# A change to a kernel

A Trainium2 kernel in Tile for eight cores. Each change is traced through the code before it is run; then its result is given, and at the end why.

## The inputs

From the reference program:

~~~python
D_MODEL = 1024
BATCH = 1
SEQ = 1024
DEPTH = 1
ATTN_HEADS = 8
HEAD_DIM = 64
ATTN_WIDTH = ATTN_HEADS * HEAD_DIM
CONV_WIDTH = D_MODEL - ATTN_WIDTH
CONV_KERNEL = 31
D_FF = 2816
FFN_KERNEL = 3
BLOCK_Q = 128
IN_WIDTH = 3 * ATTN_WIDTH + 2 * CONV_WIDTH
EPS = 1e-6
kernel_name = "hybrid_stickbreak_conformer_convffn"
_drawn_inputs = setup_float32
def setup_float32(seed: int = 0) -> dict:
    key = jax.random.key(0)
    ks = jax.random.split(key, 16)
    f32 = jnp.float32
    out_scale = (2.0 * DEPTH) ** -0.5
    def nrm(k, shape, s):
        return jax.random.normal(k, shape, f32) * s
    return {
        "x": jax.random.normal(ks[0], (BATCH, SEQ, D_MODEL), f32),
        "norm1_g": 1.0 + nrm(ks[1], (DEPTH, D_MODEL), 0.02),
        "w_in": nrm(ks[2], (DEPTH, D_MODEL, IN_WIDTH), D_MODEL ** -0.5),
        "q_norm_g": 1.0 + nrm(ks[3], (DEPTH, HEAD_DIM), 0.02),
        "k_norm_g": 1.0 + nrm(ks[4], (DEPTH, HEAD_DIM), 0.02),
        "conv_dw_w": nrm(ks[5], (DEPTH, CONV_KERNEL, CONV_WIDTH), CONV_KERNEL ** -0.5),
        "conv_dw_b": nrm(ks[6], (DEPTH, CONV_WIDTH), 0.01),
        "conv_ln_g": 1.0 + nrm(ks[7], (DEPTH, CONV_WIDTH), 0.02),
        "conv_ln_b": nrm(ks[8], (DEPTH, CONV_WIDTH), 0.01),
        "w_out": nrm(ks[9], (DEPTH, D_MODEL, D_MODEL), D_MODEL ** -0.5 * out_scale),
        "norm2_g": 1.0 + nrm(ks[10], (DEPTH, D_MODEL), 0.02),
        "w_up": nrm(ks[11], (DEPTH, D_MODEL, 2 * D_FF), D_MODEL ** -0.5),
        "ffn_dw_w": nrm(ks[12], (DEPTH, FFN_KERNEL, D_FF), FFN_KERNEL ** -0.5),
        "ffn_dw_b": nrm(ks[13], (DEPTH, D_FF), 0.01),
        "w_down": nrm(ks[14], (DEPTH, D_FF, D_MODEL), D_FF ** -0.5 * out_scale),
    }
def setup_float32(seed=0):
    import zlib
    import numpy as np
    out = dict(_drawn_inputs(seed))
    spreads = {}
    factors = {'norm1_g': 5.309,
     'q_norm_g': 8.0,
     'k_norm_g': 8.0,
     'conv_dw_b': 8.0,
     'conv_ln_g': 22.666,
     'conv_ln_b': 46.503,
     'norm2_g': 5.506,
     'ffn_dw_b': 32.201}
    for name, (base, spread) in spreads.items():
        noise = np.random.default_rng([zlib.crc32(name.encode()), seed]).standard_normal(out[name].shape)
        drawn = base * np.exp(spread * noise) if base else spread * noise
        out[name] = __import__('jax').numpy.asarray(drawn.astype(out[name].dtype))
    for name, factor in factors.items():
        out[name] = (out[name] * factor).astype(out[name].dtype)
    return out
def setup_inputs():
    return {k: jnp.asarray(v).astype(jnp.bfloat16) for k, v in setup_float32(0).items()}
~~~

## The kernel

This version passes the check below. Lines that stand in the diff are not repeated here, as marked.

~~~python
from contextlib import ExitStack
import numpy as np
import ml_dtypes
from concourse import mybir, bass
from concourse.libnrt import get_dma_mask_from_physical, logical_to_physical_core_id, CoreAddress
BF = mybir.dt.bfloat16
F32 = mybir.dt.float32
I32 = mybir.dt.int32
ALU = mybir.AluOpType
ACTF = mybir.ActivationFunctionType
ET = mybir.EngineType
GROUPS = [list(range(8))]
EPS = 1e-6
S = 1024
D = 1024
DFF = 2816
NF = DFF // 128
DEPTH = 3
T = 130
def input_shard_spec():
    return {"conv_dw_w": (None, None, ("core_a", "core_b", "hbm")),
            "conv_dw_b": (None, ("core_a", "core_b", "hbm"))}
def _constants():
    eye = np.eye(128, dtype=np.float32)
    t = np.arange(128)
    neg = np.where(t[None, :] >= t[:, None], -1e30, 0.0).astype(np.float32)
    m512 = np.full((128, 128), 1.0 / 512, np.float32)
    m1024 = np.full((128, 128), 1.0 / 1024, np.float32)
    i2 = np.concatenate([np.eye(64), np.eye(64)], 0).astype(np.float32)
    half = np.stack([t < 64, t >= 64], 1).astype(np.float32) / 64.0
    return np.concatenate([eye, half, neg, i2, m512, m1024], 1).astype(ml_dtypes.bfloat16)
def kernel(tc, ins, outs):
    nc = tc.nc
    out = outs[0]
    x = ins["x"]
    pid = nc.sync.partition_id()
    cdram = nc.inline_tensor(_constants(), name="ktable")
    fl = np.ones((8, 128), np.float32)
    fl[0] = 0.0
    fdram = nc.inline_tensor(fl, name="kflag")
    def after(a, b):
# ... lines 42 to 47 stand in the diff
        e1 = e1s.enter_context(tc.sbuf_pool(name="e1", bufs=1))
        def mm_bank(shape, dt=F32):
            return ps.tile(shape, dt, tag="mm", bufs=3, name="mmb")
        def rsqrt(eng, y, v, tmp):
            eng.tensor_scalar(y.bitcast(I32), v.bitcast(I32), -0.5, float(0x5F3759DF), ALU.mult, ALU.add)
            for _ in range(2):
# ... lines 54 to 77 stand in the diff
                            in_=ins["conv_dw_b"][:, :].unsqueeze(1).to_broadcast([1, 2, 64]))
# ... lines 79 to 87 stand in the diff
        ident = cst[:, 0:128]
        halfm = cst[:, 128:130]
        negm = cst[:, 130:258]
        i2 = cst[:, 258:322]
        m512 = cst[:, 322:450]
        m1024 = cst[:, 450:578]
        flag = sb.tile([128, 1], F32, name="flag")
        nc.sync.dma_start(out=flag[:], in_=fdram[bass.ds(pid, 1), :].rearrange("a p -> p a"))
        xo = sb.tile([128, 1024], BF, name="xo")
        nc.sync.dma_start(out=xo[:], in_=x[0, bass.ds(pid * 128, 128), :])
        xh = sb.tile([2, 1024], BF, name="xh")
        nc.sync.dma_start(out=xh[:], in_=x[0, bass.ds(((pid + 7) % 8) * 128 + 126, 2), :])
        bulk = []
        def bulk_load(o, i):
            b = nc.sync.dma_start(out=o, in_=i)
            if len(bulk) >= DEPTH:
                after(b, bulk[-DEPTH])
            bulk.append(b)
        wo = sb.tile([128, 2, 4, 1024], BF, name="wo")
        for hh in (1, 0):
            w_out_v = ins["w_out"][0, hh * 512:hh * 512 + 512, :].rearrange("(p a) n -> p a n", a=4)
            for b in range(2):
                bulk_load(wo[:, hh, 2 * b:2 * b + 2], w_out_v[:, 2 * b:2 * b + 2])
        wu = []
        w_up_v = ins["w_up"][0].rearrange("(k p) n -> p k n", p=128)
        w_dn_v = ins["w_down"][0].rearrange("(f p) n -> p f n", p=128)
        def load_up(pool, g):
            wg_ = pool.tile([128, 8, 256], BF, name=f"wug{g}")
            wv_ = pool.tile([128, 8, 256], BF, name=f"wuv{g}")
            bulk_load(wg_[:], w_up_v[:, :, g * 256:g * 256 + 256])
            bulk_load(wv_[:], w_up_v[:, :, DFF + g * 256:DFF + g * 256 + 256])
            wu.append((wg_, wv_))
# ... lines 120 to 143 stand in the diff
            nc.vector.tensor_copy(pcol2[:], pp2[:])
            nc.vector.tensor_scalar(gqk[0:64], pcol2[0:64, 0:1], 0.125, None, ALU.mult)
            nc.vector.tensor_copy(gqk[64:128], pcol2[64:128, 0:1])
            cw = pcol2[:, 2:33]
            nc.gpsimd.tensor_copy(wtab[0:64, :, 0], cw[0:64, 0:31:2])
            nc.gpsimd.tensor_copy(wtab[0:64, 1:16, 1], cw[0:64, 1:31:2])
            nc.gpsimd.tensor_copy(wtab[64:128, 0:15, 0], cw[64:128, 1:31:2])
            nc.gpsimd.tensor_copy(wtab[64:128, :, 1], cw[64:128, 0:31:2])
            nc.gpsimd.tensor_tensor(
# ... lines 153 to 160 stand in the diff
        rs = sb.tile([128, 8, 3], F32, name="rs")
        rt = sb.tile([128, 8, 3], F32, name="rt")
        rsb = sb.tile([128, 8, 3], BF, name="rsb")
# ... lines 164 to 266 stand in the diff
                z = ps.tile([128, 512], F32, tag="z", bufs=3, name="z")
                nc.tensor.matmul(z[:, 0:w], lhsT=qT[h][:, (i % 4) * 128:(i % 4) * 128 + 128], rhs=kT[c][:, 0:w],
                                 start=True, stop=(c != h))
# ... lines 270 to 388 stand in the diff
            nc.tensor.matmul(po[c][:, 0:n], lhsT=acts[f][:], rhs=wd[o // 512][:, f, o % 512:o % 512 + n],
                             start=(f == 0), stop=False)
        def resid(c):
            o, n = PIECES[c]
            for d in range(n // 128):
                nc.tensor.matmul(po[c][:, d * 128:d * 128 + 128], lhsT=x2b[:, o // 128 + d, 2:T], rhs=ident,
                                 start=False, stop=(d == n // 128 - 1))
        with tc.collective(replica_groups=GROUPS, shared_outs=[e[:] for e in ev], sems=5,
                           alternate_barrier_sems=True) as cc:
            def finish(c):
                o, n = PIECES[c]
                nc.scalar.copy(so[c][:, 0:n // 2], po[c][:, 0:n // 2])
                nc.vector.tensor_copy(so[c][:, n // 2:n], po[c][:, n // 2:n])
                for arm in tc.SwitchCoreId([ET.Pool], n=512):
                    r = arm.logical % 8
                    me = arm.pa
                    node = arm.logical // 128
                    first = (arm.logical - r) % 128
                    tgt = logical_to_physical_core_id(first, node)
                    ta = CoreAddress.from_physical(tgt)
                    cc.remote_dma(ev[c][:, r, :], so[c][:], remote_sem=cc.sems[2 + c], pid=ta.pnc, routing_id=ta.rid,
                                  dma_engine_mask=get_dma_mask_from_physical(me.phys, tgt))
                    if r == 0:
                        tot = 0
                        for q in range(8):
                            src = logical_to_physical_core_id(first + q, node)
# ... lines 415 to 442 stand in the diff
                resid(c)
                finish(c)
~~~

## The check

Each version is built for the chip and then run in the instruction-level simulator with its race detector on. The run must end, and the outputs must be finite and agree with the reference within bounds. A version can fail by a data race, a semaphore race, a deadlock, NaN or inf, wrong values, a read of memory that it has not written, or a refusal by the build. The simulator fills memory that was never written with NaN and refuses most reads of bytes that still belong to an earlier tile. Tile gives a tile its slot at its first write; tiles of one tag take their slots in the order in which the code first writes them, while other ready work may be reordered; a deadlock over slots is found when the kernel is built. The race detector takes semaphore waits and drains, with what follows from them, as order. Queue order serves between TensorE's matmuls and transposes, except in the row-tile case below; on another engine it does not order a compute instruction's write after an earlier compute instruction's read, whatever the distance. It also counts as data races, when nothing orders them, two engines on one PSUM bank and 32-partition quadrant, reads included; two matmuls from different row tiles of one tiling mode into one bank and quadrant; and two Pool instructions in which different Q7 cores both read or both write the same 16 partitions, the cores being counted from each operand's start partition. A wait on an engine's compute instruction covers its earlier compute instructions. Most reads of SBUF or PSUM bytes last written under another tensor's name are refused, padding included.

## Change 1, to the kernel above

~~~diff
--- before.py
+++ after.py
@@ -42,6 +42,7 @@
         tc.add_manual_dep(a.ins, b.ins.name,
                           mybir.DependencyInfo(mybir.DependencyClass.Sync, mybir.DependencyReason.DATA),
                           reason="order")
+    msched = ExitStack()
     with tc.sbuf_pool(name="sb", bufs=1) as sb, tc.psum_pool(name="ps", bufs=1) as ps, ExitStack() as stk:
         e0s, e1s, e2s = ExitStack(), ExitStack(), ExitStack()
         e0 = e0s.enter_context(tc.sbuf_pool(name="e0", bufs=1))
@@ -54,24 +55,34 @@
                 eng.scalar_tensor_tensor(tmp, y, -0.5, y, ALU.mult, ALU.mult)
                 eng.tensor_tensor(tmp, tmp, v, ALU.mult)
                 eng.scalar_tensor_tensor(y, tmp, 1.5, y, ALU.add, ALU.mult)
+        msched.enter_context(tc.manual_schedule())
         cst = sb.tile([128, 578], BF, name="cst")
         xs = [e1.tile([128, 1024], BF, name=f"xs{i}") for i in range(8)]
-        wi = e1.tile([128, 8, 5, 64], BF, name="wi")
-        w_in_v = ins["w_in"][0].rearrange("(k p) (s c) -> p k s c", p=128, s=5)
-        par = sb.tile([104, 128], BF, name="par")
+        wi = e1.tile([128, 40, 64], BF, name="wi")
+        w_in_v = ins["w_in"][0].rearrange("(p k) (s c) -> p (k s) c", p=128, s=5)
+        par = sb.tile([96, 128], BF, name="par")
         par2 = sb.tile([34, 128], BF, name="par2")
+        wtab = sb.tile([128, 16, 2], F32, name="wtab")
+        cph = e0.tile([128, 15 + 512], BF, name="cph")
+        snd_a = sb.tile([64, 8, T], BF, name="snd_a")
+        snd_c = sb.tile([64, 8, T], BF, name="snd_c")
+        warm = sb.tile([128, 512], BF, name="warm")
+        nc.vector.memset(warm[:], 0.0)
+        tiny = sb.tile([128, 2], F32, name="tiny")
+        nc.scalar.activation(tiny[:, 0:1], warm[:, 0:1], ACTF.Sigmoid)
         def load_x(eng, i):
             eng.dma_start(out=xs[i][:], in_=x[0, i * 128:(i + 1) * 128, :])
+        load_x(nc.sync, 0)
         nc.scalar.dma_start(out=cst[:], in_=cdram[:, :])
-        load_x(nc.sync, 0)
-        nc.scalar.dma_start(out=par[0:8, :], in_=ins["norm1_g"][0].rearrange("(a b) -> a b", b=128))
         load_x(nc.sync, 1)
+        g1b = sb.tile([128, 8], BF, name="g1b")
+        nc.scalar.dma_start(out=g1b[:], in_=ins["norm1_g"][0].rearrange("(p k) -> p k", k=8))
+        load_x(nc.sync, 2)
         nc.scalar.dma_start(out=par2[0:1, 0:64], in_=ins["q_norm_g"][:, :])
-        for k in range(8):
-            nc.sync.dma_start(out=wi[:, k], in_=w_in_v[:, k, :, bass.ds(pid * 64, 64)])
-            if k in (1, 4):
-                load_x(nc.scalar, 2 + (k > 1))
+        load_x(nc.sync, 3)
         nc.scalar.dma_start(out=par2[0:1, 64:128], in_=ins["k_norm_g"][:, :])
+        for k in range(0, 40, 20):
+            nc.sync.dma_start(out=wi[:, k:k + 20], in_=w_in_v[:, k:k + 20, bass.ds(pid * 64, 64)])
         for i in range(4, 8):
             load_x(nc.sync, i)
         nc.gpsimd.dma_start(out=par2[1:2, :].rearrange("a (h c) -> a h c", h=2),
@@ -79,9 +90,13 @@
         nc.gpsimd.dma_start(out=par2[2:33, :].rearrange("a (h c) -> a h c", h=2),
                             in_=ins["conv_dw_w"][0].unsqueeze(1).to_broadcast([31, 2, 64]))
         nc.gpsimd.dma_start(out=par2[33:34, :], in_=ins["norm2_g"][0:1, 0:128])
-        nc.gpsimd.dma_start(out=par[8:16, :], in_=ins["norm2_g"][0].rearrange("(a b) -> a b", b=128))
-        nc.gpsimd.dma_start(out=par[16:82, :], in_=ins["ffn_dw_w"][0].rearrange("k (a b) -> (k a) b", b=128))
-        nc.gpsimd.dma_start(out=par[82:104, :], in_=ins["ffn_dw_b"][0].rearrange("(a b) -> a b", b=128))
+        nc.gpsimd.memset(wtab[:], 0.0)
+        nc.gpsimd.memset(cph[:, 0:15], 0.0)
+        nc.gpsimd.memset(snd_a[:, 0, 0:2], 0.0)
+        nc.gpsimd.memset(snd_c[:, 0, 0:2], 0.0)
+        nc.gpsimd.dma_start(out=par[0:8, :], in_=ins["norm2_g"][0].rearrange("(a b) -> a b", b=128))
+        nc.gpsimd.dma_start(out=par[8:74, :], in_=ins["ffn_dw_w"][0].rearrange("k (a b) -> (k a) b", b=128))
+        nc.gpsimd.dma_start(out=par[74:96, :], in_=ins["ffn_dw_b"][0].rearrange("(a b) -> a b", b=128))
         lnp = sb.tile([128, 2, 4], BF, name="lnp")
         nc.gpsimd.dma_start(out=lnp[:, 0], in_=ins["conv_ln_g"][0].rearrange("(p a) -> p a", a=4))
         nc.gpsimd.dma_start(out=lnp[:, 1], in_=ins["conv_ln_b"][0].rearrange("(p a) -> p a", a=4))
@@ -120,24 +135,20 @@
         for g in range(10):
             load_up(sb, g)
         wg = e0.tile([128, 8, 320], BF, name="wg")
-        pcol = sb.tile([128, 104], F32, name="pcol")
+        pcol = sb.tile([128, 96], F32, name="pcol")
         pcol2 = sb.tile([128, 34], F32, name="pcol2")
         gqk = sb.tile([128, 1], F32, name="gqk")
         g1c = sb.tile([128, 8], F32, name="g1c")
-        wtab = sb.tile([128, 16, 2], F32, name="wtab")
         cmat = e0.tile([128, 32, 64], BF, name="cmat")
-        nc.gpsimd.memset(wtab[:], 0.0)
-        g2 = pcol[:, 8:16]
-        fw = pcol[:, 16:82].rearrange("p (k f) -> p k f", k=3)
-        fb = pcol[:, 82:104]
+        g2 = pcol[:, 0:8]
+        fw = pcol[:, 8:74].rearrange("p (k f) -> p k f", k=3)
+        fb = pcol[:, 74:96]
         cb = pcol2[:, 1:2]
-        def fold_g1():
-            pg = mm_bank([128, 8], BF)
-            nc.tensor.transpose(pg[:], par[0:8, :], ident[0:8, 0:8])
-            nc.vector.tensor_copy(g1c[:], pg[:])
+        def fold():
+            nc.vector.tensor_copy(g1c[:], g1b[:])
             for k in range(8):
-                eng = nc.vector if k % 2 == 0 else nc.gpsimd
-                eng.tensor_scalar(wg[:, k, :], wi[:, k].rearrange("p s c -> p (s c)"), g1c[:, k:k + 1], None, ALU.mult)
+                eng = nc.gpsimd if k in (3, 7) else nc.vector
+                eng.tensor_scalar(wg[:, k, :], wi[:, 5 * k:5 * k + 5].rearrange("p s c -> p (s c)"), g1c[:, k:k + 1], None, ALU.mult)
         def conv_params():
             pp2 = mm_bank([128, 34], BF)
             nc.tensor.transpose(pp2[:], par2[:], ident[0:34, 0:34])
@@ -153,8 +164,8 @@
                 cmat[:], i2.unsqueeze(1).to_broadcast([128, 32, 64]),
                 wtab[:].rearrange("p a b -> p (a b)").unsqueeze(2).to_broadcast([128, 32, 64]), ALU.mult)
         def late_params():
-            pp = mm_bank([128, 104], BF)
-            nc.tensor.transpose(pp[:], par[:], ident[0:104, 0:104])
+            pp = mm_bank([128, 96], BF)
+            nc.tensor.transpose(pp[:], par[:], ident[0:96, 0:96])
             nc.vector.tensor_copy(pcol[:], pp[:])
         ss = sb.tile([128, 8], F32, name="ss")
         ms = sb.tile([128, 8, 3], F32, name="ms")
@@ -164,103 +175,89 @@
         xT = [e0.tile([128, 8, 512], BF, name=f"xT{h}") for h in range(2)]
         qT = [e0.tile([64, 512], BF, name=f"qT{h}") for h in range(2)]
         kT = [e0.tile([64, 512], BF, name=f"kT{h}") for h in range(2)]
-        V = [e0.tile([128, 64], BF, name=f"V{i}") for i in range(8)]
-        cph = e0.tile([128, 15 + 512], BF, name="cph")
-        nc.gpsimd.memset(cph[:, 0:15], 0.0)
+        V = e0.tile([128, 8, 64], BF, name="V")
+        def warm_up(n):
+            for _ in range(n):
+                pw = ps.tile([128, 512], F32, tag="z", bufs=3, name="pw")
+                nc.tensor.matmul(pw[:], lhsT=warm[:, 0:128], rhs=warm[:], start=True, stop=True)
         def load_tile(i):
             h = i // 4
-            pt = mm_bank([128, 8, 128], BF)
+            pt = ps.tile([128, 8, 128], BF, tag="wt", bufs=2, name="ptx")
             for k in range(8):
-                nc.tensor.transpose(pt[:, k, :], xs[i][:, k * 128:(k + 1) * 128], ident)
-            dst = xT[h][:, :, (i % 4) * 128:(i % 4) * 128 + 128]
+                nc.tensor.transpose(pt[:, k, :], xs[i][:, k::8], ident)
+            nc.vector.tensor_copy(xT[h][:, :, (i % 4) * 128:(i % 4) * 128 + 128], pt[:])
+        def square_sum(i):
             junk = e1.tile([128, 1024], BF, tag="junk", bufs=2, name="junk")
-            if i % 2 == 0:
-                nc.vector.tensor_copy(dst, pt[:])
-                nc.scalar.activation(junk[:], xs[i][:], ACTF.Square, accum_out=ss[:, i:i + 1])
-            else:
-                nc.scalar.copy(dst, pt[:])
-                nc.vector.scalar_tensor_tensor(junk[:], xs[i][:], 1.0, xs[i][:], ALU.mult, ALU.mult,
-                                               accum_out=ss[:, i:i + 1])
-        def proj_qk(h):
+            nc.scalar.activation(junk[:], xs[i][:], ACTF.Square, accum_out=ss[:, i:i + 1])
+        pq, pm, pv, prr, pab = {}, {}, {}, {}, {}
+        def qk_mm(h, j0, j1):
+            if j0 == 0:
+                pq[h] = mm_bank([128, 512])
+            for k in range(8):
+                nc.tensor.matmul(pq[h][:, j0 * 128:j1 * 128], lhsT=wg[:, k, 0:128],
+                                 rhs=xT[h][:, k, j0 * 128:j1 * 128], start=(k == 0), stop=(k == 7))
+        def means(h):
             c = slice(h * 4, h * 4 + 4)
             nc.vector.tensor_scalar(ms[:, c, 2], ss[:, c], 1.0 / D, EPS, ALU.mult, ALU.add)
-            pq = mm_bank([128, 512])
-            for k in range(8):
-                nc.tensor.matmul(pq[:], lhsT=wg[:, k, 0:128], rhs=xT[h][:, k, :], start=(k == 0), stop=(k == 7))
+        def qk_square(h):
             sq = e0.tile([128, 512], BF, tag="sq", bufs=1, name="sq")
-            nc.scalar.activation(sq[:], pq[:], ACTF.Square)
-            pm = mm_bank([128, 4, 2])
+            nc.scalar.activation(sq[:], pq[h][:], ACTF.Square)
+            pm[h] = ps.tile([128, 4, 2], F32, tag="z", bufs=3, name="pm")
             for j in range(4):
-                nc.tensor.matmul(pm[:, j, :], lhsT=sq[:, j * 128:(j + 1) * 128], rhs=halfm, start=True, stop=True)
-            nc.vector.scalar_tensor_tensor(ms[:, c, 0:2], ms[:, c, 2:3].to_broadcast([128, 4, 2]), EPS, pm[:],
+                nc.tensor.matmul(pm[h][:, j, :], lhsT=sq[:, j * 128:(j + 1) * 128], rhs=halfm, start=True, stop=True)
+        def qk_norm(h):
+            c = slice(h * 4, h * 4 + 4)
+            nc.vector.scalar_tensor_tensor(ms[:, c, 0:2], ms[:, c, 2:3].to_broadcast([128, 4, 2]), EPS, pm[h][:],
                                            ALU.mult, ALU.add)
             rsqrt(nc.vector, rs[:, c, :], ms[:, c, :], rt[:, c, :])
             nc.vector.tensor_copy(rsb[:, c, :], rs[:, c, :])
-            prr = mm_bank([128, 512])
+        def qk_spread(h):
+            prr[h] = ps.tile([128, 512], F32, tag="z", bufs=3, name="prr")
             for w in range(2):
                 for j in range(4):
-                    nc.tensor.matmul(prr[w * 64:w * 64 + 64, j * 128:(j + 1) * 128],
+                    nc.tensor.matmul(prr[h][w * 64:w * 64 + 64, j * 128:(j + 1) * 128],
                                      lhsT=rsb[:, h * 4 + j, w:w + 1].to_broadcast([128, 64]),
                                      rhs=ident, start=True, stop=True)
+        def qk_scale(h):
             rr = e0.tile([128, 512], F32, tag="rr", bufs=2, name="rr")
-            nc.scalar.activation(rr[:], prr[:], ACTF.Copy, scale=gqk[:, 0:1])
-            nc.vector.tensor_tensor(qT[h][:], pq[0:64], rr[0:64], ALU.mult)
-            nc.vector.tensor_tensor(kT[h][:], pq[64:128], rr[64:128], ALU.mult)
-        def proj_v(h):
-            pv = mm_bank([128, 4, 64])
+            nc.scalar.activation(rr[:], prr[h][:], ACTF.Copy, scale=gqk[:, 0:1])
+            nc.vector.tensor_tensor(qT[h][:], pq[h][0:64], rr[0:64], ALU.mult)
+            nc.vector.tensor_tensor(kT[h][:], pq[h][64:128], rr[64:128], ALU.mult)
+        def v_mm(h):
+            pv[h] = mm_bank([128, 4, 64])
             for j in range(4):
                 for k in range(8):
-                    nc.tensor.matmul(pv[:, j, :], lhsT=xT[h][:, k, j * 128:(j + 1) * 128], rhs=wg[:, k, 128:192],
+                    nc.tensor.matmul(pv[h][:, j, :], lhsT=xT[h][:, k, j * 128:(j + 1) * 128], rhs=wg[:, k, 128:192],
                                      start=(k == 0), stop=(k == 7))
-            for j in range(4):
-                i = h * 4 + j
-                nc.vector.tensor_scalar(V[i][:], pv[:, j, :], rs[:, i, 2:3], None, ALU.mult)
-        def proj_ab(h):
-            prb = mm_bank([128, 512])
+        def v_scale(h):
+            nc.vector.tensor_tensor(V[:, h * 4:h * 4 + 4, :], pv[h][:],
+                                    rs[:, h * 4:h * 4 + 4, 2:3].to_broadcast([128, 4, 64]), ALU.mult)
+        def glu_mm(h):
+            prb = ps.tile([128, 512], F32, tag="z", bufs=3, name="prb")
             for j in range(4):
                 i = h * 4 + j
                 nc.tensor.matmul(prb[:, j * 128:(j + 1) * 128], lhsT=rsb[:, i, 2:3].to_broadcast([128, 128]),
                                  rhs=ident, start=True, stop=True)
             rb = e0.tile([128, 512], F32, tag="rr", bufs=2, name="rb")
             nc.scalar.copy(rb[:], prb[:])
-            pab = mm_bank([128, 512])
+            pab[h] = mm_bank([128, 512])
             for k in range(8):
-                nc.tensor.matmul(pab[:], lhsT=wg[:, k, 192:320], rhs=xT[h][:, k, :], start=(k == 0), stop=(k == 7))
+                nc.tensor.matmul(pab[h][:], lhsT=wg[:, k, 192:320], rhs=xT[h][:, k, :], start=(k == 0), stop=(k == 7))
+            prr[h] = rb
+        def glu(h):
             ab = e0.tile([128, 512], BF, tag="ab", bufs=2, name="ab")
-            nc.vector.tensor_tensor(ab[:], pab[:], rb[:], ALU.mult)
+            nc.vector.tensor_tensor(ab[:], pab[h][:], prr[h][:], ALU.mult)
             sg = e0.tile([64, 512], BF, tag="sg", bufs=2, name="sg")
             nc.scalar.activation(sg[:], ab[64:128, :], ACTF.Sigmoid)
             for p in range(2):
                 nc.gpsimd.tensor_tensor(cph[p * 64:p * 64 + 64, 15 + h * 256:15 + h * 256 + 256],
                                         ab[0:64, p::2], sg[:, p::2], ALU.mult)
-        snd_a = sb.tile([64, 8, T], BF, name="snd_a")
-        snd_c = sb.tile([64, 8, T], BF, name="snd_c")
-        nc.gpsimd.memset(snd_a[:, 0, 0:2], 0.0)
-        nc.gpsimd.memset(snd_c[:, 0, 0:2], 0.0)
         rca = sb.tile([128, 4, T], BF, name="rca")
         rcc = sb.tile([128, 4, T], BF, name="rcc")
-        for i in range(2):
-            load_tile(i)
-        fold_g1()
-        for i in range(2, 4):
-            load_tile(i)
-        conv_params()
-        proj_qk(0)
-        proj_v(0)
-        for i in range(4, 8):
-            load_tile(i)
-        e1s.close()
-        e2 = e2s.enter_context(tc.sbuf_pool(name="e2", bufs=1))
-        NP = 3
-        Pt = [e2.tile([128, 1028], F32, name=f"Pt{i}") for i in range(NP)]
-        for p_ in Pt:
-            nc.gpsimd.memset(p_[:, 0:1], 1.0)
-        count = [0]
-        def attend(i):
+        st = {}
+        def att_z(i):
             W = 128 * (i + 1)
             h = i // 4
-            P = Pt[count[0] % NP]
-            count[0] += 1
             keep = e2.tile([128, 1024], F32, tag="keep", bufs=2, name="keep")
             for c in range(h + 1):
                 w = min(512, W - c * 512)
@@ -270,119 +267,215 @@
                 if c == h:
                     nc.tensor.matmul(z[:, w - 128:w], lhsT=ident, rhs=negm, start=False, stop=True)
                 nc.scalar.activation(keep[:, c * 512:c * 512 + w], z[:, 0:w], ACTF.Sigmoid, scale=-1.0)
-            kr = keep[:, 0:W][:, ::-1]
+            st[i] = keep
+        def att_scan(i, eng):
+            W = 128 * (i + 1)
+            P = Pt[len(order) % NP]
+            order.append(i)
+            kr = st[i][:, 0:W][:, ::-1]
             nc.vector.tensor_tensor_scan(P[:, 1:W + 1], kr, kr, 1.0, ALU.mult, ALU.bypass)
             wt = e2.tile([128, 1024], BF, tag="wt", bufs=2, name="wt")
-            eng = nc.gpsimd
             eng.tensor_tensor(wt[:, 0:W], P[:, 0:W][:, ::-1], P[:, 1:W + 1][:, ::-1], ALU.subtract)
+            st[i] = wt
+        def att_turn(i):
             pt = ps.tile([128, 8, 128], BF, tag="wt", bufs=2, name="ptw")
             for j in range(i + 1):
-                nc.tensor.transpose(pt[:, j, :], wt[:, j * 128:(j + 1) * 128], ident)
+                nc.tensor.transpose(pt[:, j, :], st[i][:, j * 128:(j + 1) * 128], ident)
             WT = e2.tile([128, 8, 128], BF, tag="WT", bufs=2, name="WT")
             nc.scalar.copy(WT[:, 0:i + 1, :], pt[:, 0:i + 1, :])
-            po = mm_bank([64, 128])
+            st[i] = WT
+        def att_av(i):
+            pa = mm_bank([64, 128])
             for j in range(i + 1):
-                nc.tensor.matmul(po[:], lhsT=V[j][:], rhs=WT[:, j, :], start=(j == 0), stop=(j == i))
-            nc.vector.tensor_copy(snd_a[:, i, 2:T], po[:])
+                nc.tensor.matmul(pa[:], lhsT=V[:, j, :], rhs=st[i][:, j, :], start=(j == 0), stop=(j == i))
+            nc.scalar.copy(snd_a[:, i, 2:T], pa[:])
             if i < 7:
-                nc.vector.tensor_copy(snd_a[:, i + 1, 0:2], po[:, 126:128])
-        attend(2)
-        proj_qk(1)
-        proj_v(1)
-        attend(3)
-        proj_ab(0)
-        proj_ab(1)
-        attend(7)
-        pc = mm_bank([128, 512])
-        for m in range(16):
-            nc.tensor.matmul(pc[:], lhsT=cmat[:, 2 * m:2 * m + 2, :].rearrange("p a b -> p (a b)"),
-                             rhs=cph[:, m:m + 512], start=(m == 0), stop=(m == 15))
-        for q in range(2):
-            nc.scalar.activation(snd_c[:, :, 2 + q:T:2], pc[q * 64:q * 64 + 64, :].rearrange("p (a b) -> p a b", a=8),
-                                 ACTF.Identity, bias=cb[q * 64:q * 64 + 64])
-        nc.gpsimd.tensor_copy(snd_c[:, 1:8, 0:2], snd_c[:, 0:7, 128:130])
-        with tc.collective(replica_groups=GROUPS, shared_outs=[rcc[:]], sems=1) as cc:
-            inc = cc.remote_dma_broadcast_einops(rcc[:], snd_c[:], remote_sem=cc.sems[0],
-                                                 rearrange="R (p a) S f -> S (R p) a f", sizes=dict(a=4))
-            cc.wait_inc(cc.sems[0], inc, acquire=[rcc[:]])
-        attend(6)
-        attend(5)
+                nc.scalar.copy(snd_a[:, i + 1, 0:2], pa[:, 126:128])
+        def conv():
+            pc = mm_bank([128, 512])
+            for m in range(16):
+                nc.tensor.matmul(pc[:], lhsT=cmat[:, 2 * m:2 * m + 2, :].rearrange("p a b -> p (a b)"),
+                                 rhs=cph[:, m:m + 512], start=(m == 0), stop=(m == 15))
+            for q in range(2):
+                nc.scalar.activation(snd_c[:, :, 2 + q:T:2],
+                                     pc[q * 64:q * 64 + 64, :].rearrange("p (a b) -> p a b", a=8),
+                                     ACTF.Identity, bias=cb[q * 64:q * 64 + 64])
+            nc.gpsimd.tensor_copy(snd_c[:, 1:8, 0:2], snd_c[:, 0:7, 128:130])
+        def exchange(dst, src):
+            with tc.collective(replica_groups=GROUPS, shared_outs=[dst[:]], sems=1) as cc:
+                inc = cc.remote_dma_broadcast_einops(dst[:], src[:], remote_sem=cc.sems[0],
+                                                     rearrange="R (p a) S f -> S (R p) a f", sizes=dict(a=4))
+                cc.wait_inc(cc.sems[0], inc, acquire=[dst[:]])
+        lnf = sb.tile([128, 2, 4], F32, name="lnf")
+        xc = sb.tile([128, 4, T], BF, name="xc")
+        xq = sb.tile([128, 4, T], BF, name="xq")
+        lv = sb.tile([128, 3, T], F32, name="lv")
+        mixc = sb.tile([128, 4, T], BF, name="mixc")
+        def ln_stats():
+            pmu = mm_bank([128, T])
+            for a in range(4):
+                nc.tensor.matmul(pmu[:], lhsT=m512, rhs=rcc[:, a, :], start=(a == 0), stop=(a == 3))
+            nc.vector.tensor_tensor(xc[:], rcc[:], pmu[:].unsqueeze(1).to_broadcast([128, 4, T]), ALU.subtract)
+            nc.scalar.activation(xq[:], xc[:], ACTF.Square)
+        def ln_var():
+            pva = mm_bank([128, T])
+            for a in range(4):
+                nc.tensor.matmul(pva[:], lhsT=m512, rhs=xq[:, a, :], start=(a == 0), stop=(a == 3))
+            nc.vector.tensor_scalar(lv[:, 0], pva[:], EPS, None, ALU.add)
+            rsqrt(nc.vector, lv[:, 2], lv[:, 0], lv[:, 1])
+        def ln_apply():
+            nc.gpsimd.tensor_copy(lnf[:], lnp[:])
+            nc.gpsimd.tensor_tensor(xq[:], xc[:], lv[:, 2].unsqueeze(1).to_broadcast([128, 4, T]), ALU.mult)
+            for a in range(4):
+                nc.scalar.activation(xc[:, a], xq[:, a], ACTF.Sigmoid, scale=lnf[:, 0, a:a + 1],
+                                     bias=lnf[:, 1, a:a + 1])
+                nc.vector.tensor_scalar(mixc[:, a], xq[:, a], lnf[:, 0, a:a + 1], lnf[:, 1, a:a + 1], ALU.mult,
+                                        ALU.add)
+                nc.vector.tensor_tensor(mixc[:, a], mixc[:, a], xc[:, a], ALU.mult)
+        base = sb.tile([128, 8, T], F32, name="base")
+        def conv_out():
+            for d in range(8):
+                dc = slice(d * 128, d * 128 + 128)
+                px = mm_bank([128, T])
+                nc.tensor.matmul(px[:, 0:2], lhsT=xh[:, dc], rhs=ident[0:2, 0:2], start=True, stop=False)
+                nc.tensor.matmul(px[:, 2:T], lhsT=xo[:, dc], rhs=ident, start=False, stop=False)
+                for a in range(4):
+                    nc.tensor.matmul(px[:], lhsT=wo[:, 1, a, dc], rhs=mixc[:, a, :], start=False, stop=(a == 3))
+                if d % 2:
+                    nc.vector.tensor_copy(base[:, d], px[:])
+                else:
+                    nc.scalar.copy(base[:, d], px[:])
+        order = []
+        warm_up(6)
+        for i in range(4):
+            load_tile(i)
+            square_sum(i)
+            if i == 2:
+                conv_params()
+        warm_up(8)
+        fold()
+        means(0)
+        qk_mm(0, 0, 4)
+        square_sum(4)
+        load_tile(4)
+        qk_square(0)
+        v_mm(0)
+        square_sum(5)
+        square_sum(6)
+        square_sum(7)
+        e1s.close()
+        e2 = e2s.enter_context(tc.sbuf_pool(name="e2", bufs=1))
+        NP = 3
+        Pt = [e2.tile([128, 1028], F32, name=f"Pt{i}") for i in range(NP)]
+        for p_ in Pt:
+            nc.gpsimd.memset(p_[:, 0:1], 1.0)
+        qk_norm(0)
+        load_tile(5)
+        qk_mm(1, 0, 2)
+        qk_spread(0)
+        load_tile(6)
+        qk_mm(1, 2, 3)
+        qk_scale(0)
+        load_tile(7)
+        qk_mm(1, 3, 4)
+        v_scale(0)
+        means(1)
+        qk_square(1)
+        att_z(2)
+        v_mm(1)
+        qk_norm(1)
+        att_scan(2, nc.gpsimd)
+        att_z(3)
+        qk_spread(1)
+        glu_mm(0)
+        qk_scale(1)
+        att_scan(3, nc.gpsimd)
+        v_scale(1)
+        att_z(7)
+        att_turn(2)
+        att_scan(7, nc.gpsimd)
+        glu_mm(1)
+        att_av(2)
+        att_turn(3)
+        att_z(6)
+        glu(0)
+        att_av(3)
+        att_scan(6, nc.gpsimd)
+        glu(1)
+        att_z(5)
+        att_turn(7)
+        att_scan(5, nc.gpsimd)
+        conv()
+        att_av(7)
+        exchange(rcc, snd_c)
+        att_turn(6)
+        att_z(4)
         late_params()
-        attend(4)
-        lnf = sb.tile([128, 2, 4], F32, name="lnf")
-        nc.gpsimd.tensor_copy(lnf[:], lnp[:])
-        pmu = mm_bank([128, T])
-        for a in range(4):
-            nc.tensor.matmul(pmu[:], lhsT=m512, rhs=rcc[:, a, :], start=(a == 0), stop=(a == 3))
-        xc = sb.tile([128, 4, T], BF, name="xc")
-        nc.vector.tensor_tensor(xc[:], rcc[:], pmu[:].unsqueeze(1).to_broadcast([128, 4, T]), ALU.subtract)
-        xq = sb.tile([128, 4, T], BF, name="xq")
-        nc.gpsimd.tensor_tensor(xq[:], xc[:], xc[:], ALU.mult)
-        pva = mm_bank([128, T])
-        for a in range(4):
-            nc.tensor.matmul(pva[:], lhsT=m512, rhs=xq[:, a, :], start=(a == 0), stop=(a == 3))
-        lv = sb.tile([128, 3, T], F32, name="lv")
-        nc.vector.tensor_scalar(lv[:, 0], pva[:], EPS, None, ALU.add)
-        rsqrt(nc.vector, lv[:, 2], lv[:, 0], lv[:, 1])
-        yn = xq
-        nc.gpsimd.tensor_tensor(yn[:], xc[:], lv[:, 2].unsqueeze(1).to_broadcast([128, 4, T]), ALU.mult)
-        ysg = xc
-        mixc = sb.tile([128, 4, T], BF, name="mixc")
-        for a in range(4):
-            nc.scalar.activation(ysg[:, a], yn[:, a], ACTF.Sigmoid, scale=lnf[:, 0, a:a + 1], bias=lnf[:, 1, a:a + 1])
-            nc.gpsimd.tensor_scalar(mixc[:, a], yn[:, a], lnf[:, 0, a:a + 1], lnf[:, 1, a:a + 1], ALU.mult, ALU.add)
-        nc.gpsimd.tensor_tensor(mixc[:], mixc[:], ysg[:], ALU.mult)
-        attend(1)
-        attend(0)
-        with tc.collective(replica_groups=GROUPS, shared_outs=[rca[:]], sems=1) as cc:
-            inc = cc.remote_dma_broadcast_einops(rca[:], snd_a[:], remote_sem=cc.sems[0],
-                                                 rearrange="R (p a) S f -> S (R p) a f", sizes=dict(a=4))
-            cc.wait_inc(cc.sems[0], inc, acquire=[rca[:]])
-        base = sb.tile([128, 8, T], F32, name="base")
-        for d in range(8):
-            dc = slice(d * 128, d * 128 + 128)
-            px = mm_bank([128, T])
-            for a in range(4):
-                nc.tensor.matmul(px[:], lhsT=wo[:, 1, a, dc], rhs=mixc[:, a, :], start=(a == 0), stop=False)
-            nc.tensor.matmul(px[:, 0:2], lhsT=xh[:, dc], rhs=ident[0:2, 0:2], start=False, stop=False)
-            nc.tensor.matmul(px[:, 2:T], lhsT=xo[:, dc], rhs=ident, start=False, stop=True)
-            nc.vector.tensor_copy(base[:, d], px[:])
+        att_scan(4, nc.vector)
+        att_av(6)
+        att_turn(5)
+        att_z(1)
+        att_scan(1, nc.vector)
+        att_av(5)
+        att_turn(4)
+        att_z(0)
+        att_scan(0, nc.vector)
+        ln_stats()
+        att_av(4)
+        att_turn(1)
+        att_turn(0)
+        att_av(1)
+        att_av(0)
+        exchange(rca, snd_a)
+        ln_var()
+        ln_apply()
+        conv_out()
         e2s.close()
         e0s.close()
         late = stk.enter_context(tc.sbuf_pool(name="late", bufs=1))
+        PIECES = ((0, 512), (512, 256), (768, 256))
+        ev = [late.tile([128, 8, n], BF, name=f"ev{c}") for c, (_, n) in enumerate(PIECES)]
+        for e in ev:
+            nc.gpsimd.memset(e[:].rearrange("p a b -> p (a b)").bitcast(F32), 0.0)
         load_up(late, 10)
         wd = [late.tile([128, NF, 512], BF, name=f"wd{c}") for c in range(2)]
         for c in range(2):
             for f0 in range(0, NF, 4):
                 f1 = min(NF, f0 + 4)
                 bulk_load(wd[c][:, f0:f1], w_dn_v[:, f0:f1, c * 512:c * 512 + 512])
-        x2 = base
+        ND = 3
         x2b = late.tile([128, 8, T], BF, name="x2b")
         x2q = late.tile([128, 8, T], BF, name="x2q")
-        pms = ps.tile([128, T], F32, tag="wt", bufs=2, name="pms")
+        x2g = late.tile([128, 8, T], BF, name="x2g")
+        hT = late.tile([128, 8, T], BF, name="hT")
+        r2 = late.tile([128, 3, T], F32, name="r2")
+        epst = sb.tile([128, 1], F32, name="epst")
+        nc.gpsimd.memset(epst[:], EPS)
+        nc.scalar.activation(tiny[:, 1:2], tiny[:, 0:1], ACTF.Sqrt)
         for d in range(8):
             dc = slice(d * 128, d * 128 + 128)
             px = mm_bank([128, T])
             for a in range(4):
                 nc.tensor.matmul(px[:], lhsT=wo[:, 0, a, dc], rhs=rca[:, a, :], start=(a == 0), stop=(a == 3))
-            nc.vector.tensor_tensor(x2[:, d], px[:], base[:, d], ALU.add)
-            nc.scalar.activation(x2q[:, d], x2[:, d], ACTF.Square)
-            nc.gpsimd.tensor_copy(x2b[:, d], x2[:, d])
+            nc.vector.tensor_tensor(base[:, d], px[:], base[:, d], ALU.add)
+            nc.scalar.activation(x2q[:, d], base[:, d], ACTF.Square)
+            if d % 3 == 2:
+                nc.scalar.activation(x2g[:, d], base[:, d], ACTF.Copy, scale=g2[:, d:d + 1])
+            else:
+                nc.gpsimd.tensor_scalar(x2g[:, d], base[:, d], g2[:, d:d + 1], None, ALU.mult)
+        nc.vector.tensor_scalar(x2g[:, :, 0:2], x2g[:, :, 0:2], flag[:, 0:1], None, ALU.mult)
+        pms = ps.tile([128, T], F32, tag="wt", bufs=2, name="pms")
         for d in range(8):
             nc.tensor.matmul(pms[:], lhsT=m1024, rhs=x2q[:, d], start=(d == 0), stop=(d == 7))
-        rv = late.tile([128, 3, T], F32, name="rv")
-        nc.vector.tensor_scalar(rv[:, 0], pms[:], EPS, None, ALU.add)
-        rsqrt(nc.vector, rv[:, 2], rv[:, 0], rv[:, 1])
-        hT = [late.tile([128, T], BF, name=f"hT{d}") for d in range(8)]
+        nc.scalar.activation(r2[:, 0], pms[:], ACTF.Sqrt, bias=epst[:, 0:1])
+        nc.vector.reciprocal(r2[:, 2], r2[:, 0])
+        nc.scalar.activation(tiny[:, 1:2], tiny[:, 0:1], ACTF.Silu)
         for d in range(8):
-            nc.vector.scalar_tensor_tensor(hT[d][:], x2[:, d], g2[:, d:d + 1], rv[:, 2], ALU.mult, ALU.mult)
-        PIECES = ((0, 512), (512, 256), (768, 256))
+            eng = nc.gpsimd if d % 3 == 2 else nc.vector
+            eng.tensor_tensor(hT[:, d], x2g[:, d], r2[:, 2], ALU.mult)
         po = [ps.tile([128, 512], F32, tag="wt", bufs=2, name=f"po{c}") for c in range(2)]
         po.append(mm_bank([128, 512]))
-        ev = [late.tile([128, 8, n], BF, name=f"ev{c}") for c, (_, n) in enumerate(PIECES)]
         so = [late.tile([128, n], BF, name=f"so{c}") for c, (_, n) in enumerate(PIECES)]
-        for e in ev:
-            nc.gpsimd.memset(e[:].rearrange("p a b -> p (a b)").bitcast(F32), 0.0)
         acts = []
         def down(c, f):
             o, n = PIECES[c]
@@ -415,28 +508,44 @@
                             tot += bin(get_dma_mask_from_physical(src, me.phys)).count("1")
                         cc.wait_inc(cc.sems[2 + c], tot, acquire=[ev[c][:]])
                 nc.sync.dma_start(out=out[0].rearrange("(r p) n -> p r n", p=128)[:, :, o:o + n], in_=ev[c][:])
-            for f in range(NF):
+            def up_mm(f):
                 fs = slice((f % 2) * 128, (f % 2) * 128 + 128)
                 wgt, wvt = wu[f // 2]
+                h = x2g if f < ND else hT
                 gv = ps.tile([128, 512], F32, tag="z", bufs=3, name="gv")
                 for k in range(8):
-                    nc.tensor.matmul(gv[:, 0:T], lhsT=wgt[:, k, fs], rhs=hT[k][:], start=(k == 0), stop=(k == 7))
+                    nc.tensor.matmul(gv[:, 0:T], lhsT=wgt[:, k, fs], rhs=h[:, k, :], start=(k == 0), stop=(k == 7))
                 for k in range(8):
-                    nc.tensor.matmul(gv[:, 256:384], lhsT=wvt[:, k, fs], rhs=hT[k][:, 2:T], start=(k == 0),
+                    nc.tensor.matmul(gv[:, 256:384], lhsT=wvt[:, k, fs], rhs=h[:, k, 2:T], start=(k == 0),
                                      stop=(k == 7))
-                gt = late.tile([128, T], F32, tag="gt", bufs=2, name="gt")
-                nc.scalar.copy(gt[:], gv[:, 0:T])
-                nc.vector.tensor_scalar(gt[:, 0:2], gt[:, 0:2], flag[:, 0:1], None, ALU.mult)
-                t1 = late.tile([128, 128], F32, tag="t1", bufs=2, name="t1")
-                nc.vector.tensor_scalar(t1[:], gt[:, 0:128], fw[:, 0, f:f + 1], fb[:, f:f + 1], ALU.mult, ALU.add)
-                nc.vector.scalar_tensor_tensor(t1[:], gt[:, 1:129], fw[:, 1, f:f + 1], t1[:], ALU.mult, ALU.add)
-                t3 = late.tile([128, 128], F32, tag="t3", bufs=2, name="t3")
-                nc.vector.scalar_tensor_tensor(t3[:], gt[:, 2:130], fw[:, 2, f:f + 1], t1[:], ALU.mult, ALU.add)
-                sl = late.tile([128, 128], F32, tag="sl", bufs=2, name="sl")
-                nc.scalar.activation(sl[:], t3[:], ACTF.Silu)
+                return gv
+            def gate(f, gv):
+                src = gv
+                if f < ND:
+                    src = late.tile([128, T], F32, tag="gt", bufs=2, name="gt")
+                    nc.vector.tensor_tensor(src[:], gv[:, 0:T], r2[:, 2], ALU.mult)
+                t1 = late.tile([128, 128], F32, tag="t1", bufs=3, name="t1")
+                nc.scalar.activation(t1[:], src[:, 0:128], ACTF.Identity, scale=fw[:, 0, f:f + 1], bias=fb[:, f:f + 1])
+                nc.vector.scalar_tensor_tensor(t1[:], src[:, 1:129], fw[:, 1, f:f + 1], t1[:], ALU.mult, ALU.add)
+                nc.vector.scalar_tensor_tensor(t1[:], src[:, 2:130], fw[:, 2, f:f + 1], t1[:], ALU.mult, ALU.add)
+                return t1
+            def act(f, gv, t1):
+                nc.scalar.activation(t1[:], t1[:], ACTF.Silu)
+                if f < ND:
+                    nc.gpsimd.tensor_tensor(t1[:], t1[:], r2[:, 2, 2:T], ALU.mult)
                 a = late.tile([128, 128], BF, name=f"act{f}")
-                nc.vector.tensor_tensor(a[:], gv[:, 256:384], sl[:], ALU.mult)
+                nc.vector.tensor_tensor(a[:], gv[:, 256:384], t1[:], ALU.mult)
                 acts.append(a)
+            nc.gpsimd.tensor_copy(x2b[:], base[:])
+            prev = None
+            for f in range(NF):
+                gv = up_mm(f)
+                t1 = gate(f, gv)
+                if prev:
+                    act(*prev)
+                prev = (f, gv, t1)
+            act(*prev)
+            msched.close()
             for c in range(3):
                 for f in range(NF):
                     down(c, f)
~~~

### Trace

1. The diff, hunk by hunk.
- `msched` holds `tc.manual_schedule()` from the `cst` tile until `msched.close()` after the gate loop.
- Loads: `wi` becomes [128,40,64], `w_in` is viewed `(p k)`, `g1b` replaces the transposed norm gain, and `par` has 96 rows.
- New `warm` and `tiny`; `wtab`, `cph`, `snd_a` and `snd_c` move up.
- Projections are split into stages; `ptx` moves from tag `mm` to `wt`; `pm`, `prr` and `prb` move to `z`; `V` becomes one tile.
- Attention is split into `att_z/scan/turn/av`, interleaved by hand. `e1s.close()` now precedes `load_tile(5..7)`.
- Conv LN is staged and `conv_out` reordered. `x2g`, `hT`, `r2` and `epst` serve norm 2.
- FFN: `ND = 3` pieces use the unnormalised `x2g`; the gate is pipelined by one.

2. Does `"(p k) (s c) -> p (k s) c"` merge legally? A row is p*8+k and a column s*512+c. The k step is 2560 and the s step 512, so 5k+s steps uniformly by 512. The transfers cover 0:20 and 20:40. `fold` reads `wi[:, 5*k:5*k+5]`, which is k's five sections. `xs[i][:, k::8]` gives columns 8p+k, and `g1b` is `(p k)`, so all three agree on the contraction order.

3. `par`: rows 0:8 hold norm2, 8:74 the 66 conv rows, 74:96 the 22 biases. `pcol` slices 0:8, 8:74 and 74:96 match, and `ident[0:96, 0:96]` fits.

4. Tag `mm`, three banks, first writes in code order: pp2, pq0, pv0, pq1, pv1, pab0, pab1, pa2, pa3, pc. pq1 needs pp2, read by `pcol2`'s copy earlier. pv1 needs pq0, last read in `qk_scale(0)`, earlier. pab0 needs pv0, read in `v_scale(0)`, earlier. pab1 needs pq1, read in `qk_scale(1)`, earlier. pa2 needs pv1, read in `v_scale(1)`. For pa3, pa2 is read in `att_av(2)` and pab0 in `glu(0)`, and both precede `att_av(3)`. For pc, pab1 is read in `glu(1)`, earlier. No cycle arises.

5. Tag `z`: the `pw` tiles have no reader and free at their matmul. pm0, prr0 and pm1 fill three; z2 needs pm0, read in `qk_norm(0)`; z3 needs prr0, read in `qk_scale(0)`; prr1 needs pm1, read in `qk_norm(1)`; prb0 needs z2. `att_z(7)` writes two after `qk_scale(1)`. `prr[h] = rb` for h=0 follows `qk_scale(0)`, and for h=1 follows `qk_scale(1)`, so no PSUM tile is lost.

6. Tag `rr`, two buffers: rr0, rb0, rr1, rb1. Can rb1 be placed when rb0 is read only in `glu(0)`, after `glu_mm(1)`? rr1 is already dead after `qk_scale(1)`, so a slot is free. Even waiting on rb0 would put ACT behind a DVE multiply whose inputs are older, which is no cycle.

7. `e2` tags. `wt`: scan order 2,3,7,6,5,4,1,0. wt7 needs `att_turn(2)`, wt6 needs `att_turn(3)`, wt5 needs `att_turn(7)`, wt0 needs `att_turn(4)`; each precedes. `keep`: keep7 needs scan 2, keep6 scan 3, keep0 scan 4, all earlier. `WT`: turn(1) and turn(0) run together after `att_av(4)`, two tiles in two slots. `Pt[len(order) % NP]` goes 0,1,2,0,1,2,0,1, with column 0 kept at 1.0.

8. `e1s.close()` and then `e2`: `Pt` takes three 4112-byte tiles over the old `xs`, yet `load_tile(5)`, `(6)` and `(7)` read `xs[5..7]` afterwards. Is this a stale read or a deadlock? A release depends on all accessors of a tile, so the Pool `memset(p_[:, 0:1], 1.0)` must wait for those PE transposes. The PE path to `load_tile(7)` needs the xs7 load, `wt` banks freed by DVE, and `qk_scale(0)`. Pool's share of it, `fold` and the DMAs into `par2` among it, is all earlier on Pool. On per-engine queues Pool therefore stalls without a cycle. Whether manual scheduling places instructions in one global order, or refuses a tile after its pool closes, is not printed. This stays a real risk, but no printed line fails.

9. Partial groups in `qk_mm(1, ...)`: pieces 0:256, 256:384, 384:512, each a complete k=0..7 group. A later start clears bits, not data, over the bank (the Trainium skill's page on PSUM), so finished columns stay. Tiles 4 and 5, then 6, then 7 are transposed before each.

10. `conv_out`: `px[:, 0:2]` has start=True with M=128, clearing the bank's bits in all quadrants. `px[:, 2:T]` then finds clear bits and overwrites; the four `mixc` matmuls add over all T columns. This is the rule of the Trainium skill's PSUM page.

11. Operands: Pool touches only SBUF in `fold`, `att_scan`, `ln_apply`, `x2g`, `hT` and `act`. `v_scale` has one PSUM input. `gate` reads `gv` on ACT, then DVE; the DVE read also needs `t1`, so the readers of the bank are ordered.

12. FFN algebra. f<3 uses `x2g` = x2*g2. The gate multiplies by `r2[:, 2]` before the taps, and `act` multiplies by `r2[:, 2, 2:T]` to scale the value half. f>=3 uses `hT` = x2g*r2. The flag zeroes `x2g[:, :, 0:2]`, so the halo of core 0 is zero in both. `r2[:, 0]` is sqrt(mean+EPS) and `r2[:, 2]` its reciprocal; `r2[:, 1]` is never read. `tiny[:, 0:1]` is written before its Sqrt, and `epst` before the bias read.

13. FFN slots: `gv` holds f and f-1 of three; `t1` two of three; `gt` dies in `gate`. `pms` frees one `wt` bank before `po[1]`. `x2b` is written before `resid`.

14. Space. `sb` sums to about 121,304 bytes: wu 81,920, wo 16,384, base 4,160, snd 4,160, xo and xh 4,096, warm 1,024, and small tiles. `late`: ev 16,384, wu10 8,192, wd 45,056, four [8,T] tiles 8,320, r2 1,560, so 2,048, gt 1,040, t1 1,536, acts 5,632, giving 89,768. The total is 211,072, with about 350 of padding at 32 bytes, against about 212,800. It fits by some 1.4 KB.

15. Collectives: every core sends before its `wait_inc` in `exchange`, so a stalled Pool queue makes no cross-core cycle. `ev` is zeroed before the closing collective opens. `snd_a` row 0 halo is zeroed and later rows come from `pa[:, 126:128]`.

16. Weighing. Layouts, slots, accumulation bits and algebra close. The riskiest new access is the read of `xs[5..7]` after `e1s.close()`; it is closed by the release depending on all accessors, with Pool's memset merely stalling. If that fails, a slot deadlock at build is likeliest. The forecast is a pass.

Verdict before the run: it passes the check (chance of passing: 66 in 100).

### Result

The version passed the check.

## Why change 1 passed

A near version failed with a data race:

~~~text
concourse.bass_interp.WorkerRaceCondition: Worker process crashed during simulation: 1 (exit code 1)
Worker 1 raised bass_rust.RaceCondition: Multi-core race on ev0_1038: prior op issued by core 0, current op issued by core 7 (detected on core 0)
WRITE(ev0_1038) without proper synchronization with prior op WRITE(ev0_1038) which is core 0 Pool instruction #49, but this WRITE is only synchronized with core 0 Pool instructions through #46.
Prior Instruction I-1048 :  PL Memset wait:S[DMAHOSTGEN0_88]>=32 out=[dt.float32@ev0_1038_set:[[2048, 128], [1, 2048]]] mode=Const constant=0  update:S[Pool_88]++1 layer=timed_kernel
[cut]
~~~

From that version to this one:

~~~diff
--- before.py
+++ after.py
@@ -434,4 +434,8 @@
         e0s.close()
         late = stk.enter_context(tc.sbuf_pool(name="late", bufs=1))
+        PIECES = ((0, 512), (512, 256), (768, 256))
+        ev = [late.tile([128, 8, n], BF, name=f"ev{c}") for c, (_, n) in enumerate(PIECES)]
+        for e in ev:
+            nc.gpsimd.memset(e[:].rearrange("p a b -> p (a b)").bitcast(F32), 0.0)
         load_up(late, 10)
         wd = [late.tile([128, NF, 512], BF, name=f"wd{c}") for c in range(2)]
@@ -470,8 +474,6 @@
             eng = nc.gpsimd if d % 3 == 2 else nc.vector
             eng.tensor_tensor(hT[:, d], x2g[:, d], r2[:, 2], ALU.mult)
-        PIECES = ((0, 512), (512, 256), (768, 256))
         po = [ps.tile([128, 512], F32, tag="wt", bufs=2, name=f"po{c}") for c in range(2)]
         po.append(mm_bank([128, 512]))
-        ev = [late.tile([128, 8, n], BF, name=f"ev{c}") for c, (_, n) in enumerate(PIECES)]
         so = [late.tile([128, n], BF, name=f"so{c}") for c, (_, n) in enumerate(PIECES)]
         acts = []
@@ -535,6 +537,4 @@
                 nc.vector.tensor_tensor(a[:], gv[:, 256:384], t1[:], ALU.mult)
                 acts.append(a)
-            for e in ev:
-                nc.gpsimd.memset(e[:].rearrange("p a b -> p (a b)").bitcast(F32), 0.0)
             nc.gpsimd.tensor_copy(x2b[:], base[:])
             prev = None
~~~

The near version broke at the zeroing of `ev`, which peers also write. In `finish(c)` each core sends `so[c]` into `ev[c][:, r, :]` on `first`, so core 7 writes the buffer that core 0 clears. `cc.wait_inc` guards only core 0's own later accesses to `ev[c]`; it cannot hold a peer's write behind core 0's memset.

The line that keeps it right is `nc.gpsimd.memset(e[:].rearrange("p a b -> p (a b)").bitcast(F32), 0.0)`, now placed just after `late` opens and ahead of `with tc.collective(... shared_outs=[e[:] for e in ev] ...)`. The near version had the same memset inside that block, after the helper definitions and before `x2b`. Its message names the Pool Memset I-1048 on `ev0_1038`, 2048 fp32 words a partition, which is 8 x 512 bf16. It says that core 7's write was synchronized with core 0's Pool only through #46, while the memset was #49.

The message gives the deciding rule: a peer's write must be synchronized past the memset. Likely that sync comes from entering the collective, whose internals are not printed, and core 7's op is likely the `cc.remote_dma` of `finish(0)`. In this version the memset stands before that entry, and the run shows no race.

On a chip. No chip run of this version is shown, and a pass in the simulator leaves that open.

The trace in hindsight. The forecast was right. Step 15 held the deciding fact in one clause: "`ev` is zeroed before the closing collective opens". It did not name the peers' writes or what orders them, and step 16 ranked `xs[5..7]` as the riskiest access instead. Two clauses are false, without harm to the forecast. Step 8 says that the PE path to `load_tile(7)` needs `qk_scale(0)`; no TensorE instruction up to those transposes reads its results or waits for a bank that it frees. Step 11 says that `gate` reads `gv` on ACT, then DVE; that holds from f = 3 on, while for f < 3 only DVE reads `gv` and ACT reads the SBUF tile `gt`. Recounted: 121,304 + 89,768 = 211,072 bytes, and the `mm`, `z`, `wt` and `keep` orders hold. Step 8 rested partly on how manual scheduling places tiles, which is not printed; the pass settles that `load_tile(5)` to `load_tile(7)` after `e1s.close()` build and run in the simulator, and that the space of step 14 suffices. Step 6's aside on waiting for `rb0` is not run.

To carry over. When a buffer that peers write through a collective is first cleared locally, check that the clear stands before the collective in whose body the peers send, or that something else that the peers wait for orders it ahead of their sends; `cc.wait_inc` orders the owner's later accesses, not a peer's write after the owner's clear.
